# A change to a kernel

A Trainium2 kernel in raw Bass. Each change is traced through the code before it is run; then its result is given, and at the end why.

## The inputs

From the reference program:

~~~python
D_MODEL = 1024
BATCH = 1
SEQ = 1024
DEPTH = 1
CHUNK = 64
HEAD_DIM = 64
D_MIX = D_MODEL
ROPE_THETA = 10000.0
NORM_EPS = 1e-6
SUBLN_EPS = 1e-5
NEG_INF = -1e30
SWA_WIDTH = D_MIX // 2
SWA_HEADS = SWA_WIDTH // HEAD_DIM
SWA_KV_HEADS = 2
SWA_GROUP = SWA_HEADS // SWA_KV_HEADS
SWA_WINDOW = 128
SWA_WINDOW_CHUNKS = SWA_WINDOW // CHUNK
DIFF_WIDTH = D_MIX - SWA_WIDTH
DIFF_HEADS = DIFF_WIDTH // (2 * HEAD_DIM)
Q_BLOCK = 128
Q_A = SWA_HEADS * HEAD_DIM
K_A = SWA_KV_HEADS * HEAD_DIM
V_A = SWA_KV_HEADS * HEAD_DIM
G_A = SWA_WIDTH
Q_B = DIFF_HEADS * 2 * HEAD_DIM
K_B = DIFF_HEADS * 2 * HEAD_DIM
V_B = DIFF_HEADS * 2 * HEAD_DIM
G_B = DIFF_WIDTH
IN_COLS = [Q_A, K_A, V_A, G_A, Q_B, K_B, V_B, G_B]
SPLITS = [int(v) for v in np.cumsum(IN_COLS)[:-1]]
D_IN = int(sum(IN_COLS))
kernel_name = "hymba_swa_sink_diffattn_gated_trunk"
_drawn_inputs = setup_inputs
def setup_inputs(seed: int = 0) -> dict:
    key = jax.random.key(seed)
    ks = jax.random.split(key, 12)
    f32 = jnp.float32
    x = jax.random.normal(ks[0], (BATCH, SEQ, D_MODEL), f32)
    norm_w = 1.0 + 0.02 * jax.random.normal(ks[1], (DEPTH, D_MODEL), f32)
    w_in = jax.random.normal(ks[2], (DEPTH, D_MODEL, D_IN), f32) * D_MODEL ** -0.5
    sinks = 0.5 * jax.random.normal(ks[3], (DEPTH, SWA_HEADS), f32)
    lambda_q1 = 0.1 * jax.random.normal(ks[4], (DEPTH, HEAD_DIM), f32)
    lambda_k1 = 0.1 * jax.random.normal(ks[5], (DEPTH, HEAD_DIM), f32)
    lambda_q2 = 0.1 * jax.random.normal(ks[6], (DEPTH, HEAD_DIM), f32)
    lambda_k2 = 0.1 * jax.random.normal(ks[7], (DEPTH, HEAD_DIM), f32)
    subln_w = 1.0 + 0.02 * jax.random.normal(ks[8], (DEPTH, 2 * HEAD_DIM), f32)
    w_o = jax.random.normal(ks[9], (DEPTH, D_MIX, D_MODEL), f32) * D_MIX ** -0.5
    final_norm_w = 1.0 + 0.02 * jax.random.normal(ks[10], (D_MODEL,), f32)
    return {"x": x, "norm_w": norm_w, "w_in": w_in, "sinks": sinks,
            "lambda_q1": lambda_q1, "lambda_k1": lambda_k1,
            "lambda_q2": lambda_q2, "lambda_k2": lambda_k2,
            "subln_w": subln_w, "w_o": w_o, "final_norm_w": final_norm_w}
def setup_inputs(seed=0):
    import zlib
    import numpy as np
    out = dict(_drawn_inputs(seed))
    spreads = {}
    factors = {'norm_w': 3.843,
     'sinks': 64.0,
     'lambda_k1': 5.688,
     'lambda_q2': 6.038,
     'subln_w': 25.096,
     'final_norm_w': 8.493}
    for name, (base, spread) in spreads.items():
        noise = np.random.default_rng([zlib.crc32(name.encode()), seed]).standard_normal(out[name].shape)
        drawn = base * np.exp(spread * noise) if base else spread * noise
        out[name] = __import__('jax').numpy.asarray(drawn.astype(out[name].dtype))
    for name, factor in factors.items():
        out[name] = (out[name] * factor).astype(out[name].dtype)
    return out
~~~

## The kernel

This version passes the check below. Parts that the changes do not touch are left out, as marked.

~~~python
from contextlib import ExitStack
import numpy as np
import concourse.bass as bass
from concourse import mybir
F32 = mybir.dt.float32
F32R = mybir.dt.float32r
ALU = mybir.AluOpType
ACT = mybir.ActivationFunctionType
AX_X = mybir.AxisListType.X
P = 128
S = 1024
D = 1024
HD = 64
KD = D // P
NS = S // P
HALF = 512
NEG = -1e30
CHUNK = 64
NB = 4
SCALE = HD ** -0.5
LAMBDA_INIT = 0.8 - 0.6
NORM_EPS = 1e-6
SUBLN_EPS = 1e-5
QA, KA, VA, GA, QB, KB, VB, GB = 0, 512, 640, 768, 1280, 1792, 2304, 2816
def weight_tiles():
    tiles = [("kb", 0), ("qb", 0), ("vb", 0)]
    for h, beside in zip(range(1, NB), (("va", 0), ("qa", 0), ("qa", 1))):
        tiles += [("kb", h), ("vb", h), ("qb", h), beside]
    tiles += [("qa", 2), ("qa", 3), ("ka", 0), ("gb", 0)] + [("ga", t) for t in range(4)]
    tiles += [("gb", h) for h in range(1, NB)]
    return tiles
TILES = weight_tiles()
NT = len(TILES)
STACKED = ("qb", "kb")
PROLOGUE = 4
WA = NB * NS
COLUMNS = {"qa": QA, "ka": KA, "va": VA, "ga": GA, "qb": QB, "kb": KB, "vb": VB, "gb": GB}
def make_plan():
    plan, waiting, unstacked, loads = [], [], [], []
    def project(half, a=0, b=3 * KD):
        plan.append(("proj", half, a, b))
    def evacuate(half):
        for n in loads:
            plan.append(("load", n + 2))
        loads.clear()
        plan.append(("copy", half))
        waiting.append(half)
    def refill(half):
        if half[1] == 1 and half[0] + 2 < NT:
            plan.append(("split", half[0] + 2))
            loads.append(half[0] + 2)
    def place(keep=0):
        while len(waiting) > keep:
            half = waiting.pop(0)
            plan.append(("place", half))
            if TILES[half[0]][0] in STACKED:
                unstacked.append(half)
    def stack():
        plan.extend(("stack", half) for half in unstacked)
        unstacked.clear()
    def settle(keep=0):
        place(keep)
        stack()
    def attend(ahead):
        for v in ahead:
            plan.extend(("scores", v, m) for m in range(2) if v < WA or m == v % 2)
            plan.append(("softmax", v))
    plan += [("xsquare", s) for s in range(3)] + [("xnorm", 0)]
    for s in range(NS):
# ... lines 70 to 73 left out
        if s >= 3:
            half, a = [((0, 0), 0), ((0, 0), 12), ((1, 0), 0), ((1, 0), 12), ((0, 1), 0)][s - 3]
            project(half, a, 12 + a if s < NS - 1 else 24)
            if s != 3 and s != 5:
                evacuate(half)
                refill(half)
                settle(1)
    plan += [("lambda",)]
    for half in ((1, 1), (2, 0), (2, 1)):
# ... lines 83 to 96 left out
    for w in range(steps):
# ... lines 98 to 108 left out
        if w < len(fills):
            refill(fills[w])
        place()
        if w == len(fills) - 1:
            plan += [("load", n) for n in range(NT + 2, NT + KD)]
# ... lines 114 to 128 left out
PLAN = make_plan()
def build(nc, x, norm_w, w_in, sinks, lq1, lk1, lq2, lk2, subln_w, w_o, final_w, cos_t, sin_t, out):
# ... lines 131 to 133 left out
    with ExitStack() as ctx:
        def keep(name, shape, dt=F32):
            return ctx.enter_context(nc.sbuf_tensor(name, shape, dt))
# ... lines 137 to 140 left out
        o_b = keep("o_b", [P, NB, NS, P])
        raw = keep("raw", [P, 2, HALF])
        swp = keep("swp", [P, 2, HALF])
        o_sq = keep("o_sq", [P, 4, P])
        minus_half = keep("minus_half", [P, 8])
        ss = keep("ss", [P, 6, 8])
        ms = keep("ms", [P, 6, 8])
        rstd = keep("rstd", [P, 6, 8])
        lam_in = keep("lam_in", [P, 4, HD])
        lam_s = keep("lam_s", [P, 8])
        lam_junk = keep("lam_junk", [P, 2, HD])
        neg_lam = keep("neg_lam", [P, 1])
        sub_w = keep("sub_w", [P, 1])
# ... lines 154 to 160 left out
        with ExitStack() as early:
            def first(name, shape, dt=F32):
                return early.enter_context(nc.sbuf_tensor(name, shape, dt))
            kb = first("kb", [P, 2, 2, S], F32R)
            qb = first("qb", [P, 2, 2, S], F32R)
            vb = first("vb", [P, 2, NS, P])
            qa = first("qa", [P, 4, S])
            va = first("va", [P, NS, P])
            pr = first("pr", [P, 2, S])
            at = first("at", [P, 2, S])
            aT = first("aT", [P, 2, HALF])
            cos = first("cos", [P, S])
            sin = first("sin", [P, S])
            xT_hi = first("xT_hi", [P, KD, S], F32R)
            xT_lo = first("xT_lo", [P, KD, S], F32R)
        with ExitStack() as tail:
            def last_of(name, shape, dt=F32):
                return tail.enter_context(nc.sbuf_tensor(name, shape, dt))
            ka = last_of("ka", [P, 2, S])
            _mix_place = last_of("mix_place", [P, 2, 2, KD, P])
            gA = last_of("gA", [P, 4, S])
# ... lines 182 to 184 left out
            res = last_of("res", [P, 2, D])
            fin_w = last_of("fin_w", [P, D])
            _sin_place = last_of("sin_place", [P, D])
            wo_hi = last_of("wo_hi", [P, KD, D], F32R)
            with nc.sbuf_tensor("wo_in", [P, KD, D], F32) as wo_in:
                pass
            wo_lo = last_of("wo_lo", [P, KD, D], F32R)
        with ExitStack() as last:
            mix_parts = last.enter_context(nc.sbuf_tensor("mix_parts", [P, 3, 2, KD, P], F32R))
        x_in = o_b[:].rearrange("p h i e -> p (h i e)").rearrange("p (b d) -> p b d", d=D)
        mixB = o_b[:].rearrange("p h i e -> p h (i e)")
        norm_row = at[:, 1, :]
        at_a = at[:].rearrange("p b (h k) -> p b h k", h=4)
        pr_a = pr[:].rearrange("p b (h k) -> p b h k", h=4)
        def psum(name, shape):
            return ctx.enter_context(nc.psum_tensor(name, shape, F32))
        pS = psum("pS", [P, 2, 1024])
        pT = psum("pT", [P, 2, HALF])
        pO = psum("pO", [P, HALF])
        pP = psum("pP", [P, HALF])
        pS_a = pS[:].rearrange("p b (h k) -> p b h k", h=4)
        def sem(name):
            return ctx.enter_context(nc.semaphore(name))
        const_in = sem("const_in")
        norm_in = sem("norm_in")
        table_in = sem("table_in")
        x_in_s = [sem(f"x_in{b}") for b in range(4)]
        const_ok = sem("const_ok")
        lam_dot = sem("lam_dot")
        lam_exp = sem("lam_exp")
        x_ss = sem("x_ss")
        x_rstd = sem("x_rstd")
        x_norm = sem("x_norm")
        turn_ok = sem("turn_ok")
        turn_act = sem("turn_act")
        turn_dve = sem("turn_dve")
        xhi_ok = sem("xhi_ok")
        w_in_s = [sem(f"w_in{b}") for b in range(2)]
        wo_in_s = [sem(f"wo_in{e}") for e in range(KD)]
        w_hi_ok = sem("w_hi_ok")
        w_lo_ok = sem("w_lo_ok")
        proj_ok = sem("proj_ok")
        copy_ok = sem("copy_ok")
        gate_ok = sem("gate_ok")
        swap_s = [sem(f"swap{b}") for b in range(2)]
        rope_mul = sem("rope_mul")
        rope_ok = sem("rope_ok")
        stack_hi = sem("stack_hi")
        stack_lo = sem("stack_lo")
        stack_s = [sem(f"stack{b}") for b in range(2)]
        ka_zero = sem("ka_zero")
        scores_ok = [sem(f"scores_ok{m}") for m in range(2)]
        max_ok = [sem(f"max_ok{m}") for m in range(2)]
        exp_ok = [sem(f"exp_ok{m}") for m in range(2)]
        esink_ok = sem("esink_ok")
        at_ok = sem("at_ok")
        av_ok = sem("av_ok")
        o_copied = sem("o_copied")
        o_ss = sem("o_ss")
        o_rstd = sem("o_rstd")
        o_norm = sem("o_norm")
        mixa_ok = sem("mixa_ok")
        mhi_ok = sem("mhi_ok")
        mlo_ok = sem("mlo_ok")
        out_ok = sem("out_ok")
        y_ok = sem("y_ok")
        y_ss = sem("y_ss")
        y_rstd = sem("y_rstd")
        res_ok = sem("res_ok")
        x_again_s = [sem(f"x_again{b}") for b in range(2)]
        fin_in = sem("fin_in")
        stored = [sem(f"stored{b}") for b in range(2)]
        dve_chain = sem("dve_chain")
        pool_chain = sem("pool_chain")
        projs = [st[1] for st in PLAN if st[0] == "copy"]
        kind_of = [TILES[t][0] for t, _ in projs]
        number = {ph: n for n, ph in enumerate(projs)}
        def count(n, kinds):
            return sum(k in kinds for k in kind_of[:n])
        ROTARY, VALUE, GATE = ("qa", "ka", "qb", "kb"), ("va", "vb"), ("ga", "gb")
        def bank_no(n):
            return n % 4 if n < PROLOGUE else 4
        def bank(n):
            b = bank_no(n)
            return pP[:, :] if b == 4 else pS[:, b // 2, (b % 2) * HALF:(b % 2 + 1) * HALF]
        turns = []
        for st in PLAN:
            if st[0] == "xturn":
                turns += [("x", st[1], r) for r in range(2)]
            if st[0] == "place" and TILES[st[1][0]][0] in VALUE:
                turns.append(("v", st[1]))
            if st[0] == "place" and TILES[st[1][0]][0] == "gb":
                turns.append(("o", st[1]))
            if st[0] == "turns":
                w = st[1]
                n_turns = (w % NS + 4) // 4 if w < WA else (1 if w < WA + 2 else 2)
                turns += [("a", w, r) for r in range(n_turns)]
        turn_no = {t: n for n, t in enumerate(turns)}
        att_turns = [t for t in turns if t[0] == "a"]
        att_no = {t: n for n, t in enumerate(att_turns)}
        def turns_of(w):
            return [t for t in att_turns if t[1] == w]
        def turns_read(n, kinds):
            return sum(t[0] in kinds for t in turns[:n + 1])
        def wait_bank_free(pe, n):
            earlier = [j for j in range(n) if bank_no(j) == bank_no(n)]
            if earlier:
                pe.wait_ge(copy_ok, earlier[-1] + 1)
                if kind_of[earlier[-1]] in GATE:
                    pe.wait_ge(gate_ok, count(earlier[-1] + 1, GATE))
        def wait_stage_free(eng, n):
            if n < 2:
                return
            if kind_of[n - 2] == "gb":
                eng.wait_ge(turn_dve, turns_read(turn_no[("o", projs[n - 2])], ("x", "o")))
            elif kind_of[n - 2] == "ga":
                eng.wait_ge(gate_ok, count(n - 1, GATE))
            elif kind_of[n - 2] in VALUE:
                eng.wait_ge(turn_ok, turn_no[("v", projs[n - 2])] + 1)
            elif kind_of[n - 2] == "kb":
                eng.wait_ge(stack_s[n % 2], stacked(n - 2))
            elif kind_of[n - 2] == "qb":
                eng.wait_ge(stack_lo, count(n - 1, STACKED))
            else:
                eng.wait_ge(rope_ok, count(n - 1, ROTARY))
        def swaps(n):
            return 64 * sum(kind_of[j] in ROTARY for j in range(n % 2, n + 1, 2))
        def stacked(n):
            return 16 * sum({"kb": 2, "qb": 4}.get(kind_of[j], 0) for j in range(n % 2, n + 1, 2))
        def tile_done(kind, j, half=1):
            return number[(TILES.index((kind, j)), half)] + 1
        def o_visit(w):
            return w // 4 if w < WA else NS + w - WA
        def visit(w):
            return w if w < WA else WA + (w - WA) // 2
        def o_stat(stat, v):
            return stat[:, 2 + v // 2, 4 * (v % 2):4 * (v % 2) + 4]
        def stack_places(half):
            (kind, j), frames, n = TILES[half[0]], slice(half[1] * HALF, (half[1] + 1) * HALF), number[half]
            for m in range(2):
                rows = slice(m * HD, (m + 1) * HD)
                if kind == "kb":
                    yield rows, kb[rows, j % 2, m, frames], raw[rows, n % 2, :].bitcast(F32R)
                else:
                    yield rows, qb[rows, 0, m, frames], qb[rows, 1, m, frames]
        def wo_raw(e):
            return w_raw[:, (NT + e) % 2].rearrange("p k c -> p (k c)") if e < 2 else wo_in[:, e, :]
        def mix_part(i):
            return (i + 1) % 3
        def out_banks(i):
            return pT[:].rearrange("p b c -> p (b c)") if i % 3 == 2 else pS[:, i % 3, :]
        def columns_a(i):
            return (P, P) if i == 0 else (CHUNK, P + CHUNK)
        block = ctx.enter_context(nc.Block())
        @block.sync
        def _(sp):
            def load_w(n):
# ... lines 342 to 347 left out
                if n >= NT:
                    e = n - NT
                    dst = wo_raw(e)
                    for g in range(2):
                        r = g * 4 * HD + e * HD if e < 4 else e * P + g * HD
                        sp.dma_start(dst[g * HD:(g + 1) * HD], w_o[0, r:r + HD, :]).then_inc(wo_in_s[e], 16)
                    return
                kind, j = TILES[n]
                for g in range(2):
                    if kind in ("qa", "ga"):
                        c = COLUMNS[kind] + g * 4 * HD + j * HD
                        sp.dma_start(w_raw[:, b, :, g * HD:(g + 1) * HD], w_cols[:, :, c:c + HD]).then_inc(w_in_s[b], 16)
                    else:
                        c = COLUMNS[kind] + j * P
                        k = slice(g * KD // 2, (g + 1) * KD // 2)
                        sp.dma_start(w_raw[:, b, k, :], w_cols[:, k, c:c + P]).then_inc(w_in_s[b], 16)
            sp.dma_start(x_in[:, 0, :], x_rows[:, 0, :]).then_inc(x_in_s[0], 16)
# ... lines 365 to 368 left out
            load_w(1)
            for dst, src in ((lam_in[:, 0], lq1[0:1, :].broadcast_to([P, HD])),
                             (lam_in[:, 1], lk1[0:1, :].broadcast_to([P, HD])),
                             (lam_in[:, 2], lq2[0:1, :].broadcast_to([P, HD])),
                             (lam_in[:, 3], lk2[0:1, :].broadcast_to([P, HD])),
                             (sub_w[:], subln_w.rearrange("l e -> e l")),
                             (sink[:], sinks[0:1, :].broadcast_to([P, 8]))):
                sp.dma_start(dst, src).then_inc(const_in, 16)
            sp.dma_start(cos[:], cos_t).then_inc(table_in, 16)
            sp.dma_start(sin[:], sin_t).then_inc(table_in, 16)
            for st in PLAN:
                if st[0] == "xturn" and st[1] + 4 < NS:
                    s = st[1] + 4
                    sp.wait_ge(turn_ok, 2 * st[1] + 2)
                    sp.dma_start(x_in[:, s % 4, :], x_rows[:, s, :]).then_inc(x_in_s[s % 4], 16)
                if st[0] == "load":
                    load_w(st[1])
                if st[0] == "copy" and TILES[st[1][0]][0] in ROTARY:
                    n = number[st[1]]
                    sp.wait_ge(copy_ok, n + 1)
                    for q in range(4):
                        to, fr = 32 * q, 32 * (q ^ 1)
                        sp.dma_start(swp[to:to + 32, n % 2, :], raw[fr:fr + 32, n % 2, :]).then_inc(swap_s[n % 2], 16)
                if st[0] == "stack":
                    (t, half), n = st[1], number[st[1]]
                    kind, j = TILES[t]
                    frames = slice(half * HALF, (half + 1) * HALF)
                    low, high = slice(0, HD), slice(HD, P)
                    sp.wait_ge(stack_lo, count(n + 1, STACKED))
                    if kind == "kb":
                        k, lo = kb[:, j % 2].bitcast(F32), raw[:, n % 2, :]
                        copies = [(k[high, 0, frames], lo[low]), (k[low, 1, frames], lo[high])]
                    else:
                        q = qb[:].bitcast(F32)
                        copies = [(q[high, 1 - v, 0, frames], q[low, v, 0, frames]) for v in range(2)]
                        copies += [(q[low, 1 - v, 1, frames], q[high, v, 1, frames]) for v in range(2)]
                    for dst, src in copies:
                        sp.dma_start(dst, src).then_inc(stack_s[n % 2], 16)
                if st == ("msplit", 0):
                    sp.wait_ge(rope_ok, count(len(projs), ROTARY))
                    sp.dma_start(fin_w[:], final_w.rearrange("(o d) -> o d", o=1).broadcast_to([P, D])).then_inc(fin_in, 16)
                    sp.wait_ge(av_ok, len(att_turns))
# ... lines 411 to 421 left out
        def _(pe):
            def turn(t, blocks):
                n = turn_no[t]
                if n >= 2 and turns[n - 2][0] in ("x", "o"):
                    pe.wait_ge(turn_dve, turns_read(n - 2, ("x", "o")))
                elif n >= 2:
                    pe.wait_ge(turn_act, turns_read(n - 2, ("a", "v")))
                for k, src in enumerate(blocks):
                    tr = pe.transpose(pT[:, n % 2, k * P:(k + 1) * P], src, ident[:])
                tr.then_inc(turn_ok, 1)
            pe.wait_ge(const_ok, 1)
            for st in PLAN:
# ... lines 434 to 438 left out
                if st[0] == "proj":
                    (t, half), a, b = st[1:]
                    n = number[st[1]]
                    if a == 0:
                        if half == 0:
# ... lines 444 to 483 left out
                if st[0] == "scores" and st[1] >= WA:
                    w, m = st[1:]
                    i = (w - WA) // 2
                    if i == 0:
                        pe.wait_ge(rope_ok, count(tile_done("ka", 0), ROTARY))
                    pe.wait_ge(exp_ok[m], visit(w))
                    c, nk = columns_a(i)
# ... lines 491 to 504 left out
                if st[0] == "values":
# ... lines 506 to 508 left out
                    for t in turns_of(w):
# ... lines 510 to 519 left out
                        else:
                            i = (w - WA) // 2
                            if i == 0:
                                v = ("v", (TILES.index(("va", 0)), 1))
                                pe.wait_ge(turn_act, turns_read(turn_no[v], ("a", "v")))
                            k = i - len(turns_of(w)) + 1 + t[2]
# ... lines 526 to 528 left out
                if st[0] == "out":
                    blocks = range(st[1], st[1] + st[2])
                    for i in blocks:
                        if i < 2:
                            pe.wait_ge(exp_ok[i], WA + NS)
                        elif i == 2:
                            pe.wait_ge(turn_act, turns_read(len(turns) - 1, ("a", "v")))
                            pe.wait_ge(turn_dve, turns_read(len(turns) - 1, ("x", "o")))
# ... lines 537 to 539 left out
                    for k in range(KD):
# ... lines 541 to 543 left out
                        for i in blocks:
                            mix_hi, mix_lo = mix_parts[:, mix_part(i), 0, k, :], mix_parts[:, mix_part(i), 1, k, :]
                            for c in range(2):
                                cols = slice(c * HALF, (c + 1) * HALF)
                                for mix, wo in ((mix_hi, wo_hi), (mix_hi, wo_lo), (mix_lo, wo_hi)):
                                    mm = pe.matmul(out_banks(i)[:, cols], mix, wo[:, k, cols],
                                                   start=(k == 0 and mix is mix_hi and wo is wo_hi),
                                                   stop=(k == KD - 1 and mix is mix_lo))
                            if k == KD - 1:
                                mm.then_inc(out_ok, 1)
        @block.scalar
        def _(act):
            def copy(out_, in_, scale=1.0):
                return nc.scalar.activation(out_, in_, ACT.Copy, scale=scale)
            for st in PLAN:
# ... lines 559 to 575 left out
                if st[0] == "split":
                    n = st[1]
                    if n < NT:
                        act.wait_ge(w_in_s[n % 2], 32 * (n // 2 + 1))
                        if n >= 2:
                            act.wait_ge(proj_ok, number[(n - 2, 1)] + 1)
                        copy(w_hi[:, n % 2], w_raw[:, n % 2]).then_inc(w_hi_ok, 1)
                    else:
# ... lines 584 to 587 left out
                if st[0] == "copy":
                    n = number[st[1]]
                    act.wait_ge(proj_ok, n + 1)
                    wait_stage_free(act, n)
                    if kind_of[n] in GATE:
                        nc.scalar.activation(raw[:, n % 2, :], bank(n), ACT.Tanh, scale=0.5).then_inc(copy_ok, 1)
                    else:
                        copy(raw[:, n % 2, :], bank(n), SCALE if kind_of[n][0] == "q" else 1.0).then_inc(copy_ok, 1)
                if st[0] == "stack":
                    n = number[st[1]]
                    act.wait_ge(rope_ok, count(n + 1, ROTARY))
                    kind, j = TILES[st[1][0]]
                    if kind == "kb" and j >= 2:
                        for m in range(2):
                            act.wait_ge(scores_ok[m], NS * (j - 1))
                    if kind == "qb" and j >= 1:
                        for m in range(2):
                            act.wait_ge(scores_ok[m], NS * (j - 1) + 4 * (st[1][1] + 1))
                    for rows, hi, lo in stack_places(st[1]):
                        ins = copy(hi, raw[rows, n % 2, :])
                    ins.then_inc(stack_hi, 1)
                if st[0] == "place" and TILES[st[1][0]][0] in VALUE:
                    n = turn_no[("v", st[1])]
                    (t, half), j = st[1], TILES[st[1][0]][1]
                    act.wait_ge(turn_ok, n + 1)
                    if TILES[t][0] == "vb":
                        if j >= 2:
                            act.wait_ge(av_ok, sum(x_[1] < NS * (j - 1) for x_ in att_turns))
                        dst = vb[:, j % 2, 4 * half:4 * half + 4, :]
                    else:
                        dst = va[:, 4 * half:4 * half + 4, :]
                    copy(dst, pT[:, n % 2, :].rearrange("p (k s) -> p k s", k=4)).then_inc(turn_act, 1)
                if st[0] == "softmax":
                    w = st[1]
# ... lines 622 to 639 left out
                if st[0] == "turns":
                    for t in turns_of(st[1]):
                        n, a = turn_no[t], att_no[t]
                        act.wait_ge(turn_ok, n + 1)
                        if a >= 2:
                            act.wait_ge(av_ok, a - 1)
                        width = P * min(4, st[1] % NS + 1 - 4 * t[2]) if st[1] < WA else HALF
                        copy(aT[:, a % 2, 0:width], pT[:, n % 2, 0:width]).then_inc(turn_act, 1)
                if st[0] == "values":
                    w = st[1]
                    if w >= WA or w % 4 == 3:
                        act.wait_ge(av_ok, att_no[turns_of(w)[-1]] + 1)
                    if w < WA and w % 4 == 3:
                        h, i = w // NS, w % NS
                        if w >= 7:
# ... lines 655 to 657 left out
                    if w >= WA:
                        i, r = (w - WA) // 2, slice((w % 2) * HD, (w % 2 + 1) * HD)
                        copy(mixA[r, :, i * P:(i + 1) * P], pO[r, :].rearrange("p (k e) -> p k e", k=4)).then_inc(o_copied, 1)
                if st[0] == "msplit":
# ... lines 662 to 680 left out
        def _(dve):
            chain = [0]
            def link(ins):
                chain[0] += 1
                ins.then_inc(dve_chain, 1)
                dve.wait_ge(dve_chain, chain[0])
            for st in PLAN:
                if st[0] == "lambda":
                    dve.wait_ge(const_in, 16 * 6)
                    for j in range(2):
                        nc.vector.tensor_tensor_reduce(out=lam_junk[:, j], in0=lam_in[:, 2 * j], in1=lam_in[:, 2 * j + 1], scale=1.0,
                                                       scalar=0.0, op0=ALU.mult, op1=ALU.add,
                                                       accum_out=lam_s[:, j:j + 1]).then_inc(lam_dot, 1)
                    link(nc.vector.tensor_scalar(neg_sink[:], sink[:], -1.0, None, ALU.mult))
                    link(nc.vector.tensor_scalar(sub_ws[:], sub_w[:], (1.0 - LAMBDA_INIT) * 0.5, None, ALU.mult))
                    dve.wait_ge(lam_exp, 1)
                    link(nc.vector.tensor_tensor(lam_s[:, 4:5], lam_s[:, 2:3], lam_s[:, 3:4], ALU.subtract))
                    link(nc.vector.tensor_scalar(neg_lam[:], lam_s[:, 4:5], -1.0, -LAMBDA_INIT, ALU.mult, ALU.add))
                if st[0] == "xnorm":
                    s = st[1]
                    if s == 0:
                        dve.wait_ge(norm_in, 16)
                    dve.wait_ge(x_rstd, s + 1)
                    nc.vector.scalar_tensor_tensor(out=x_in[:, s % 4, :], in0=x_in[:, s % 4, :], scalar=rstd[:, 0, s:s + 1],
                                                   in1=norm_row, op0=ALU.mult, op1=ALU.mult).then_inc(x_norm, 1)
                if st[0] == "xturn":
                    s = st[1]
                    for r in range(2):
                        n = turn_no[("x", s, r)]
                        dve.wait_ge(xhi_ok, 2 * s + r + 1)
                        hi = xT_hi[:, 4 * r:4 * r + 4, s * P:(s + 1) * P]
                        nc.vector.tensor_tensor(xT_lo[:, 4 * r:4 * r + 4, s * P:(s + 1) * P],
                                                pT[:, n % 2, :].rearrange("p (k s) -> p k s", k=4),
                                                hi.bitcast(F32), ALU.subtract).then_inc(turn_dve, 1)
                if st[0] == "split" and st[1] < NT:
                    n = st[1]
                    dve.wait_ge(w_hi_ok, n + 1)
                    nc.vector.tensor_tensor(w_lo[:, n % 2], w_raw[:, n % 2], w_hi[:, n % 2].bitcast(F32),
                                            ALU.subtract).then_inc(w_lo_ok, 1)
                if st[0] == "copy" and TILES[st[1][0]][0] in GATE:
                    n = number[st[1]]
                    dve.wait_ge(copy_ok, n + 1)
                    (t, half), j = st[1], TILES[st[1][0]][1]
                    if TILES[t][0] == "ga":
                        dve.wait_ge(av_ok, sum(x_[1] < WA for x_ in att_turns))
                        dst = gA[:, j, half * HALF:(half + 1) * HALF]
                    else:
                        dst = swp[:, n % 2, :]
                    nc.vector.scalar_tensor_tensor(out=dst, in0=raw[:, n % 2, :], scalar=1.0, in1=bank(n),
                                                   op0=ALU.add, op1=ALU.mult).then_inc(gate_ok, 1)
                if st[0] == "place":
                    (t, half), n = st[1], number[st[1]]
                    kind, j = TILES[t]
                    frames = slice(half * HALF, (half + 1) * HALF)
                    if kind in ROTARY:
                        if n == 0:
                            dve.wait_ge(table_in, 32)
                        dve.wait_ge(swap_s[n % 2], swaps(n))
                        link(nc.vector.tensor_tensor(raw[:, n % 2, :], raw[:, n % 2, :], cos[:, frames], ALU.mult))
                        dve.wait_ge(rope_mul, count(n + 1, ROTARY))
                        if kind in STACKED:
                            places = [(slice(0, P), raw[:, n % 2, :])]
                        elif kind == "qa":
                            places = [(slice(0, P), qa[:, j, frames])]
                        else:
                            half_rows = [slice(m * HD, (m + 1) * HD) for m in range(2)]
                            places = [(r, ka[r, m, frames]) for m, r in enumerate(half_rows)]
                            dve.wait_ge(ka_zero, 1)
                        for rows, dst in places:
                            sum_ = nc.vector.tensor_tensor(dst, raw[rows, n % 2, :], swp[rows, n % 2, :], ALU.add)
                        sum_.then_inc(rope_ok, 1)
                    if kind == "gb":
                        tn = turn_no[("o", st[1])]
                        dve.wait_ge(turn_ok, tn + 1)
                        dve.wait_ge(gate_ok, count(n + 1, GATE))
                        nc.vector.scalar_tensor_tensor(out=mixB[:, j, frames], in0=pT[:, tn % 2, :], scalar=sub_ws[:, 0:1],
                                                       in1=swp[:, n % 2, :], op0=ALU.mult,
                                                       op1=ALU.mult).then_inc(turn_dve, 1)
                if st[0] == "stack":
                    n = number[st[1]]
                    dve.wait_ge(stack_hi, count(n + 1, STACKED))
                    for rows, hi, lo in stack_places(st[1]):
                        ins = nc.vector.tensor_tensor(lo, raw[rows, n % 2, :], hi.bitcast(F32), ALU.subtract)
                    ins.then_inc(stack_lo, 1)
                if st[0] == "gate":
                    i = st[1]
                    dve.wait_ge(o_copied, NS + 2 * i + 2)
                    dve.wait_ge(gate_ok, count(tile_done("ga", 3), GATE))
                    rows = mixA[:, :, i * P:(i + 1) * P]
                    nc.vector.scalar_tensor_tensor(out=rows, in0=rows, scalar=0.5, in1=gA[:, :, i * P:(i + 1) * P],
                                                   op0=ALU.mult, op1=ALU.mult).then_inc(mixa_ok, 1)
                if st[0] == "softmax" and st[1] < WA:
                    w = st[1]
                    keys = (w % NS + 1) * P
                    for m in range(2):
                        dve.wait_ge(scores_ok[m], w + 1)
                        link(nc.vector.memset(pS[0:CHUNK, m, keys - CHUNK:keys], NEG))
                        nc.vector.tensor_reduce(nmax[:, m, 0:1], pS[:, m, 0:keys], AX_X, ALU.max,
                                                negate=True).then_inc(max_ok[m], 1)
                    for m in range(2):
                        dve.wait_ge(exp_ok[m], w + 1)
                    link(nc.vector.reciprocal(rinv[:, :, 0:1], rsum[:, :, 0:1]))
                    link(nc.vector.tensor_scalar(rinv[:, 1, 1:2], rinv[:, 1, 0:1], neg_lam[:, 0:1], None, ALU.mult))
                    link(nc.vector.tensor_scalar(pr[:, 1, 0:keys], pr[:, 1, 0:keys], rinv[:, 1, 1:2], None, ALU.mult))
                    if w >= 2:
                        dve.wait_ge(turn_ok, turn_no[turns_of(w - 2)[-1]] + 1)
                    nc.vector.scalar_tensor_tensor(out=at[:, w % 2, 0:keys], in0=pr[:, 0, 0:keys], scalar=rinv[:, 0, 0:1],
                                                   in1=pr[:, 1, 0:keys], op0=ALU.mult, op1=ALU.add).then_inc(at_ok, 1)
                if st[0] == "softmax" and st[1] >= WA:
                    w = st[1]
                    m, i = w % 2, (w - WA) // 2
                    c, nk = columns_a(i)
                    dve.wait_ge(scores_ok[m], visit(w) + 1)
                    link(nc.vector.memset(pS_a[0:CHUNK, m, :, 3 * CHUNK:4 * CHUNK], NEG))
                    if i > 0:
                        link(nc.vector.memset(pS_a[CHUNK:P, m, :, CHUNK:2 * CHUNK], NEG))
                    link(nc.vector.tensor_reduce(nmax[:, m, :], pS_a[:, m, :, c:c + nk], AX_X, ALU.max, negate=True))
                    link(nc.vector.tensor_tensor(nmax[:, m, :], nmax[:, m, :], neg_sink[:, 4 * m:4 * m + 4], ALU.min))
                    nc.vector.tensor_tensor(esink[:, 0, :], nmax[:, m, :], neg_sink[:, 4 * m:4 * m + 4],
                                            ALU.subtract).then_inc(max_ok[m], 1)
                    dve.wait_ge(exp_ok[m], visit(w) + 1)
                    dve.wait_ge(esink_ok, w - WA + 1)
                    link(nc.vector.tensor_tensor(rsum[:, m, :], rsum[:, m, :], esink[:, 1, :], ALU.add))
                    link(nc.vector.reciprocal(rinv[:, m, :], rsum[:, m, :]))
                    dve.wait_ge(turn_ok, turn_no[turns_of(w - 2)[-1]] + 1)
                    if w < WA + 2:
                        nc.vector.memset(at_a[:, m, :, 0:CHUNK], 0.0)
                    nc.vector.tensor_tensor(at_a[:, m, :, c:c + nk], pr_a[:, m, :, c:c + nk],
                                            rinv[:, m, :].unsqueeze(2).broadcast_to([P, 4, nk]), ALU.mult).then_inc(at_ok, 1)
                if st[0] == "values" and st[1] < WA and st[1] % 4 == 3:
                    v = o_visit(st[1])
                    dve.wait_ge(o_copied, v + 1)
                    nc.vector.tensor_reduce(o_stat(ss, v), o_sq[:], AX_X, ALU.add).then_inc(o_ss, 1)
                if st[0] == "values" and st[1] % 4 == 0 and 4 <= st[1] <= WA:
                    v = o_visit(st[1]) - 1 if st[1] < WA else NS - 1
                    dve.wait_ge(o_rstd, v + 1)
                    rows = o_b[:, v // 2, 4 * (v % 2):4 * (v % 2) + 4, :]
                    nc.vector.tensor_tensor(rows, rows, o_stat(rstd, v).unsqueeze(2).broadcast_to([P, 4, P]),
                                            ALU.mult).then_inc(o_norm, 1)
                if st[0] == "msplit":
                    i = st[1]
                    dve.wait_ge(mhi_ok, i + 1)
                    for g, mix in enumerate((mixA, mixB)):
                        hi, lo_ = (mix_parts[:, mix_part(i), part, 4 * g:4 * g + 4, :] for part in range(2))
                        lo = nc.vector.tensor_tensor(lo_, mix[:, :, i * P:(i + 1) * P], hi.bitcast(F32), ALU.subtract)
                    lo.then_inc(mlo_ok, 1)
                if st[0] == "result":
                    i = st[1]
                    b = i % 2
                    if i == 0:
                        dve.wait_ge(fin_in, 16)
                    dve.wait_ge(out_ok, i + 1)
                    dve.wait_ge(x_again_s[b], 16 * (i // 2 + 1))
                    nc.vector.tensor_tensor(y[:, b, :], out_banks(i), x_again[:, b, :], ALU.add).then_inc(y_ok, 1)
                    dve.wait_ge(y_rstd, i + 1)
                    nc.vector.scalar_tensor_tensor(out=res[:, b, :], in0=y[:, b, :], scalar=rstd[:, 1, i:i + 1],
                                                   in1=fin_w[:], op0=ALU.mult, op1=ALU.mult).then_inc(res_ok, 1)
        @block.gpsimd
        def _(pool):
            chain = [0]
            def link(ins):
                chain[0] += 1
                ins.then_inc(pool_chain, 1)
                pool.wait_ge(pool_chain, chain[0])
            def inverse_root(stat, sums, scale, eps, done):
                mean, root = stat
                link(nc.gpsimd.tensor_scalar(mean, sums, scale, eps, ALU.mult, ALU.add))
                nc.gpsimd.tensor_tensor(root, mean, minus_half[:, 0:root.shape[1]], ALU.pow).then_inc(done, 1)
            link(nc.gpsimd.memset(minus_half[:], -0.5))
            link(nc.gpsimd.memset(ident[:], 0.0))
            nc.gpsimd.affine_select(out=ident[:], in_=ident[:], compare_op=ALU.not_equal, fill=1.0, base=0,
                                    pattern=[[-1, P]], channel_multiplier=1).then_inc(const_ok, 1)
            for st in PLAN:
                if st[0] == "xnorm":
                    s = st[1]
                    pool.wait_ge(x_ss, s + 1)
                    inverse_root((ms[:, 0, s:s + 1], rstd[:, 0, s:s + 1]), ss[:, 0, s:s + 1], 1.0 / D, NORM_EPS, x_rstd)
                if st[0] == "split" and st[1] >= NT:
                    n = st[1]
                    pool.wait_ge(w_hi_ok, n + 1)
                    nc.gpsimd.tensor_tensor(wo_lo[:, n - NT, :], wo_raw(n - NT),
                                            wo_hi[:, n - NT, :].bitcast(F32), ALU.subtract).then_inc(w_lo_ok, 1)
                if st[0] == "copy" and TILES[st[1][0]][0] in ROTARY:
                    n = number[st[1]]
                    half = st[1][1]
                    frames = slice(half * HALF, (half + 1) * HALF)
                    if n == 0:
                        pool.wait_ge(table_in, 32)
                    pool.wait_ge(swap_s[n % 2], swaps(n))
                    nc.gpsimd.tensor_tensor(swp[:, n % 2, :], swp[:, n % 2, :], sin[:, frames],
                                            ALU.mult).then_inc(rope_mul, 1)
                if st == ("values", 3 * NS - 1):
                    for m in range(2):
                        pool.wait_ge(scores_ok[m], 3 * NS)
                    nc.gpsimd.memset(ka[:], 0.0).then_inc(ka_zero, 1)
                if st[0] == "values" and st[1] < WA and st[1] % 4 == 3:
                    v = o_visit(st[1])
                    pool.wait_ge(o_ss, v + 1)
                    inverse_root((o_stat(ms, v), o_stat(rstd, v)), o_stat(ss, v), 1.0 / P, SUBLN_EPS, o_rstd)
                if st[0] == "result":
                    i = st[1]
                    pool.wait_ge(y_ss, i + 1)
                    inverse_root((ms[:, 1, i:i + 1], rstd[:, 1, i:i + 1]), ss[:, 1, i:i + 1], 1.0 / D, NORM_EPS, y_rstd)
def rotary_tables():
    inv_freq = (1.0 / (np.float32(10000.0) ** (np.arange(0, HD, 2, dtype=np.float32) / np.float32(HD)))).astype(np.float32)
    freqs = np.arange(S, dtype=np.float32)[None, :] * inv_freq[:, None]
    c, s = np.cos(freqs.astype(np.float64)), np.sin(freqs.astype(np.float64))
    return (np.concatenate([c, c] * 2).astype(np.float32), np.concatenate([-s, s] * 2).astype(np.float32))
_INS = ["x", "norm_w", "w_in", "sinks", "lambda_q1", "lambda_k1", "lambda_q2", "lambda_k2", "subln_w", "w_o",
        "final_norm_w"]
def kernel(**inputs):
    import concourse.bacc as bacc
    from concourse.bass_utils import run_bass_kernel_spmd
    nc = bacc.Bacc("TRN2", target_bir_lowering=False, num_devices=1)
    arrays, args = {}, []
    cos_t, sin_t = rotary_tables()
    for name, a in [(n, inputs[n]) for n in _INS] + [("cos", cos_t), ("sin", sin_t)]:
        arrays[f"in_{name}"] = np.ascontiguousarray(a)
        args.append(nc.dram_tensor(f"in_{name}", arrays[f"in_{name}"].shape, F32, kind="ExternalInput").ap())
    args.append(nc.dram_tensor("out", (1, S, D), F32, kind="ExternalOutput").ap())
    build(nc, *args)
    r = run_bass_kernel_spmd(nc, [arrays], core_ids=[0])
    return r.results[0]["out"]
~~~

## The check

Each version is built for the chip and then run in the instruction-level simulator with its race detector on. The run must end, and the outputs must be finite and agree with the reference within bounds. A version can fail by a data race, a semaphore race, a deadlock, NaN or inf, wrong values, a read of memory that it has not written, or a refusal by the build. The simulator fills memory that was never written with NaN and refuses most reads of bytes that still belong to an earlier tile.

## Change 1, to the kernel above

~~~diff
--- before.py
+++ after.py
@@ -227,7 +227,7 @@
         copy_ok = sem("copy_ok")
         gate_ok = sem("gate_ok")
         swap_s = [sem(f"swap{b}") for b in range(2)]
-        rope_mul = sem("rope_mul")
+        rope_cos = sem("rope_cos")
         rope_ok = sem("rope_ok")
         stack_hi = sem("stack_hi")
         stack_lo = sem("stack_lo")
@@ -736,19 +736,8 @@
                         if n == 0:
                             dve.wait_ge(table_in, 32)
                         dve.wait_ge(swap_s[n % 2], swaps(n))
-                        link(nc.vector.tensor_tensor(raw[:, n % 2, :], raw[:, n % 2, :], cos[:, frames], ALU.mult))
-                        dve.wait_ge(rope_mul, count(n + 1, ROTARY))
-                        if kind in STACKED:
-                            places = [(slice(0, P), raw[:, n % 2, :])]
-                        elif kind == "qa":
-                            places = [(slice(0, P), qa[:, j, frames])]
-                        else:
-                            half_rows = [slice(m * HD, (m + 1) * HD) for m in range(2)]
-                            places = [(r, ka[r, m, frames]) for m, r in enumerate(half_rows)]
-                            dve.wait_ge(ka_zero, 1)
-                        for rows, dst in places:
-                            sum_ = nc.vector.tensor_tensor(dst, raw[rows, n % 2, :], swp[rows, n % 2, :], ALU.add)
-                        sum_.then_inc(rope_ok, 1)
+                        nc.vector.tensor_tensor(raw[:, n % 2, :], raw[:, n % 2, :], cos[:, frames],
+                                                ALU.mult).then_inc(rope_cos, 1)
                     if kind == "gb":
                         tn = turn_no[("o", st[1])]
                         dve.wait_ge(turn_ok, tn + 1)
@@ -867,8 +856,23 @@
                     if n == 0:
                         pool.wait_ge(table_in, 32)
                     pool.wait_ge(swap_s[n % 2], swaps(n))
-                    nc.gpsimd.tensor_tensor(swp[:, n % 2, :], swp[:, n % 2, :], sin[:, frames],
-                                            ALU.mult).then_inc(rope_mul, 1)
+                    link(nc.gpsimd.tensor_tensor(swp[:, n % 2, :], swp[:, n % 2, :], sin[:, frames], ALU.mult))
+                if st[0] == "place" and TILES[st[1][0]][0] in ROTARY:
+                    (t, half), n = st[1], number[st[1]]
+                    kind, j = TILES[t]
+                    frames = slice(half * HALF, (half + 1) * HALF)
+                    pool.wait_ge(rope_cos, count(n + 1, ROTARY))
+                    if kind in STACKED:
+                        places = [(slice(0, P), raw[:, n % 2, :])]
+                    elif kind == "qa":
+                        places = [(slice(0, P), qa[:, j, frames])]
+                    else:
+                        pool.wait_ge(ka_zero, 1)
+                        half_rows = [slice(m * HD, (m + 1) * HD) for m in range(2)]
+                        places = [(r, ka[r, m, frames]) for m, r in enumerate(half_rows)]
+                    for rows, dst in places:
+                        sum_ = nc.gpsimd.tensor_tensor(dst, raw[rows, n % 2, :], swp[rows, n % 2, :], ALU.add)
+                    sum_.then_inc(rope_ok, 1)
                 if st == ("values", 3 * NS - 1):
                     for m in range(2):
                         pool.wait_ge(scores_ok[m], 3 * NS)
~~~

### Trace

1. The diff, hunk by hunk.
- Hunk 1: semaphore `rope_mul` is renamed `rope_cos`; the count of semaphores is unchanged.
- Hunk 2 (vector, "place", ROTARY): the cos multiply on `raw[:, n % 2, :]` loses its `link` and increments `rope_cos`. The wait on `rope_mul`, the wait on `ka_zero`, the add into `raw`/`qa`/`ka` and its `rope_ok` increment are removed.
- Hunk 3 (gpsimd): the sin multiply on `swp[:, n % 2, :]` becomes a `link` on `pool_chain`. A new "place" branch waits on `rope_cos` (and `ka_zero` for ka), does the add and increments `rope_ok`.

2. Legality of the new operands. `raw`, `swp`, `qa` and `ka` are all `nc.sbuf_tensor` with default `F32`. No PSUM operand reaches gpsimd. For ka the rows are 0:64 and 64:128, the same rows on destination and both inputs. Each partition reads only itself, so no operand is illegal.

3. Inputs of the add. Is `raw` multiplied before the pool reads it? The vector engine increments `rope_cos` once per rotary "place"; the pool waits `rope_cos >= count(n + 1, ROTARY)`. `settle(1)` and `place()` pop `waiting` in order of evacuation, so places follow `number`. The printed prologue evacuates (0,0) kb, (1,0) qb, (0,1) kb as n = 0, 1, 2, with waits 1, 2, 3. The fourth, (1,1) qb, needs 4. Value halves add nothing to either side. There are 4 kb + 4 qb + 4 qa + 1 ka = 13 rotary tiles, so the last wait is 26 against 26 increments. `swp` is finished by `link(...)` at the earlier "copy" step: the pool waits on `pool_chain` before going on. Both inputs are covered.

4. The removed `link` on the vector engine. Which vector instruction touches `raw[:, n % 2]` after the cos multiply? At "stack": `dve.wait_ge(stack_hi, count(n + 1, STACKED))`, and the scalar engine increments `stack_hi` only after `act.wait_ge(rope_ok, count(n + 1, ROTARY))`. `rope_ok` comes from the pool add, which waited on `rope_cos`. The chain cos multiply → add → `stack_hi` → subtract holds. The `chain` counter lives inside `link`, so `dve_chain` values stay consistent.

5. Reuse of the slots `raw` and `swp` two halves later. `wait_stage_free` holds the scalar copy of half n until half n−2 is released: `stack_s` for kb, `stack_lo` for qb, `rope_ok` for qa and ka. All three lie downstream of the add. The swap DMA into `swp` waits `copy_ok >= n + 1`, and the gb gate write into `swp` waits the same, so both follow the release. The removed `rope_mul` wait guarded only the add's read of `swp`, which `pool_chain` now guards.

6. Two adds, one increment, for ka. `sum_.then_inc(rope_ok, 1)` sits on the second add (rows 64:128) only. Does its completion cover the first add (rows 0:64)? The Trainium skill, "GPSIMD Engine Reference", says an instruction completes once all eight cores have signalled, idle ones included, and that each core begins the next instruction after finishing its share of the previous one. Its warning concerns reading partitions another core wrote in the previous instruction; these two adds share no partition. On that reading the second completion follows the first add's work.

7. The write into `qa`. The removed vector block had no wait specific to `qa`; its implicit ordering was its place in the vector queue. `qa` belongs to the `early` stack, after `kb` (8 KiB × 2 = 16 KiB per partition), `qb` (16 KiB) and `vb` (8 KiB), so at offset 40–56 KiB. No printed line writes or reads those bytes before the qa places, and the readers (SWA scores) wait `rope_ok >= count(tile_done("ka", 0), ROTARY)` = 26. Nothing is lost here.

8. The write into `ka`, which reuses the first 8 KiB of `kb` (`kb[:, 0]`). The memset at `("values", 23)` waits `scores_ok[m] >= 24`, after the last reader of `kb[:, 0]` (head 2, w = 16..23). The add waits `ka_zero >= 1`, which also fences it against the memset on the same engine.

9. Deadlock suspicion: `ka_zero` is now incremented and awaited on one queue. If ("place", ka half 0) came before ("values", 23) in `PLAN`, the pool would wait for ever. The deciding lines of `make_plan` (83–128) are left out. The printed vector code constrains the order. In the old version the vector engine blocked on `ka_zero` at the ka place. The pool reaches ("values", 23) only after passing ("values", 19), which waits `o_ss` from the vector engine's own ("values", 19) step. It also needs `scores_ok >= 24`. So the ka place lies after ("values", 19) in the passing plan; the window between steps 19 and 23 needs a count.

10. Locating ka in the fills. `TILES` has 3 prologue tiles, then 12 (indices 3–14), then qa2 = 15, qa3 = 16, ka = 17. Tiles 0–2 give six halves in the printed prologue. The loop uses `fills[w]`, one half per w. If fills begins at tile 3, ka half 0 is entry (17 − 3) × 2 = 28 and half 1 is entry 29, with `place()` in the same trip. Both are past w = 23. If the prologue took tile 3 too, the entries are 26 and 27, still later. The constant `3 * NS - 1` = 23 fits this: the memset is done before the ka place. The definition of `fills` is unseen, but the printed tile order puts the memset first.

11. New cross-queue cycles. The pool now blocks on `rope_cos` at "place". The vector engine reaches that same plan step after waiting on earlier steps only: `swap_s` from the "copy" step, `x_rstd` and `o_rstd` from pool steps earlier in the plan. In the prologue the vector "xnorm" s needs pool "xnorm" s, which stands at the same position; a pool "place" before it needs only the vector "place" before it. Consumers of `rope_ok` ("stack", later "copy", scores, "msplit") are later steps. The vector engine waits on less than before, and every new wait points at the same or an earlier step.

12. Values. The add is the same fp32 sum with the same operands and destinations. The in-place case `raw = raw + swp` is elementwise on identical access patterns.

13. Weighing. No certain fault was found. The riskiest new access is the pool add into `ka[r, m, frames]` over the old `kb` bytes, closed by `pool.wait_ge(ka_zero, 1)` with the memset earlier on the queue by the count in step 10. A deadlock remains possible only if the unseen plan placed ka before step 23. The forecast is a pass.

Verdict before the run: it passes the check (chance of passing: 82 in 100).

### Result

The version failed with a data race.

~~~text
RaceCondition: Serialization hazard (Pool instruction with Q7 core 0 reading SBUF partitions 64-79 then Pool instruction with Q7 core 4 reading SBUF partitions 64-79): the earlier instruction is Pool instruction #90 and engine Pool is only synchronized with Pool instructions through #88 when the current instruction issues; two Q7 cores both reading, or both writing, the same 16 SBUF partitions at the same time can corrupt data and hang the Pool engine (seen on trn2 hardware). Make the Pool engine wait for the earlier instruction's completion before it issues the current one.
Earlier instruction:
I-5902 :  PL TensorTensor out=[dt.float32@ka_set+132096:[[2048, 64], [1, 512]]] in=[dt.float32@raw_set+65536:[[1024, 64], [1, 512]], dt.float32@swp_set+65536:[[1024, 64], [1, 512]]] op=AluOpType.add  update:S[rope_ok]++1
Current instruction:
I-5904 :  PL TensorTensor wait:S[swap1]>=768 out=[dt.float32@swp_set+512:[[1024, 128], [1, 512]]] in=[dt.float32@swp_set+512:[[1024, 128], [1, 512]], dt.float32@sin_set+512:[[1024, 128], [1, 512]]] op=AluOpType.mult  update:S[pool_chain]++1
~~~

## Trying a fix

The message sets Pool instruction #90, the `ka` add with outputs from partition 64, against the following sin multiply on `swp[:, 1, :]`. Pool cores are counted from the operand's start partition. In `ka[64:128]` core 0 therefore reads partitions 64-79; in the 128-partition multiply core 4 reads them. The Pool has waited only through #88. The change moved the add to the Pool with `sum_.then_inc(rope_ok, 1)` but no wait of the Pool's own, and the multiply's swap wait does not cover #90. Step 6 compared only the two adds. A repair can make the Pool wait for the second add before its next full-height instruction. A `rope_ok` wait directly after the increment does so for both `ka` halves. The other printed Pool operands start at partition 0.

~~~diff
--- before.py
+++ after.py
@@ -874,4 +874,5 @@
                         sum_ = nc.gpsimd.tensor_tensor(dst, raw[rows, n % 2, :], swp[rows, n % 2, :], ALU.add)
                     sum_.then_inc(rope_ok, 1)
+                    pool.wait_ge(rope_ok, count(n + 1, ROTARY))
                 if st == ("values", 3 * NS - 1):
                     for m in range(2):
~~~

Each rotary place adds one to `rope_ok`, in the order of `number`, so `count(n + 1, ROTARY)` is exactly the add just issued and the wait cannot block for ever. Later increments come after the wait, so it brings no semaphore race. The two `ka` adds use the same cores on disjoint partitions and need nothing between them. The remaining risk is a second fault after the first `ka` half, hidden so far by the early stop; it weighs little. Chance of passing: 90 in 100.

The patched version passed the check.

The run confirms that the wait cures the fault, in the simulator and not on a chip. It is placed wider than needed: it also follows every full-height `qa`, `qb` and `kb` add, whose neighbours use the same core for each partition. That gives up the overlap of those adds with the Pool's next instruction. The rest of the change is kept.

## Why change 1 failed

The rule comes from the message: two Q7 cores must not both read, or both write, the same 16 partitions at once. Before the change the half-height adds ran on the vector engine, and every printed Pool compute instruction started at partition 0, so each core kept its own partitions. The message cites corruption and hangs on trn2.

The trace in hindsight. Step 6 reached the right instruction and stopped early: "these two adds share no partition". It compared the adds only with each other. No step asked which Pool instruction follows the second add, or whether the same core serves rows 64:128 in a half-height and a full-height instruction.

The printed code showed the gap. `half_rows` brings the first printed Pool instruction that starts at partition 64, and the next sin multiply waited only on `swap_s`.

Step 13 therefore named the wrong risk: `ka_zero` fences the memset, not the successor. Step 10's strict tile order, with the prologue in its printed order, does not fit the message: it would put 13 rotary halves in slot 1 by ka's half 1, a wait of 832, while I-5904 waits for 768 = 12 × 64. The deadlock of step 9 did not appear, and the patched version keeps that `ka_zero` wait.

To carry over. When a change moves an instruction to gpsimd and its operands start at a partition other than 0, such as rows 64:128, check that the pool waits for completion between it and each earlier or later pool instruction in which a different Q7 core reads, or writes, the same 16 partitions, even when they touch different bytes. A full-width instruction that starts at partition 0 is one such case. Instructions that give those partitions to the same core do not need this wait when they touch different bytes.
